# Slot count of the work pool's [128, 256] scratch tiles in a fused attention, gating and memory decoder layer

A Trainium2 kernel in Tile, reviewed for correctness before it was run.

## The reference

~~~python
import jax, jax.numpy as jnp
from jax import lax
import numpy as np
D_MODEL = 2048
BATCH = 1
SEQ = 256
DEPTH = 1
N_MEM = 256
ATT_HEAD_DIM = 128
ATT_WIDTH = D_MODEL // 2
ATT_HEADS = ATT_WIDTH // ATT_HEAD_DIM
MOBA_BLOCK = 256
MOBA_TOPK = 3
Q_CHUNK = 64
SGU_WIDTH = D_MODEL // 2
SGU_CHUNK = 128
SGU_GROUP_DIM = 128
SGU_GROUPS = SGU_WIDTH // SGU_GROUP_DIM
MEM_HEADS = 4
MEM_WIDTH = D_MODEL // 2
MEM_HEAD_DIM = MEM_WIDTH // MEM_HEADS
N_BRANCH = 3
DN_ALPHA = (2 * DEPTH) ** 0.25
DN_BETA = (8 * DEPTH) ** -0.25
LN_EPS = 1e-5
IN_WIDTHS = (ATT_WIDTH, ATT_WIDTH, ATT_WIDTH, ATT_WIDTH,
             SGU_WIDTH, SGU_WIDTH, SGU_WIDTH,
             MEM_WIDTH, MEM_WIDTH,
             N_BRANCH * D_MODEL)
kernel_name = 'moba_gmlp_memxattn_gated_hybrid'
def _layer_norm(x, g, b):
    xf = x.astype(jnp.float32)
    mu = xf.mean(-1, keepdims=True)
    var = jnp.square(xf - mu).mean(-1, keepdims=True)
    return ((xf - mu) * lax.rsqrt(var + LN_EPS) * g + b).astype(x.dtype)
def _moba_attention(q, k, v):
    b, s, h, dh = q.shape
    nb = -(-s // MOBA_BLOCK)
    n_sel = min(MOBA_TOPK, nb)
    pad = nb * MOBA_BLOCK - s
    q = q.transpose(0, 2, 1, 3)
    k = jnp.pad(k.transpose(0, 2, 1, 3), ((0, 0), (0, 0), (0, pad), (0, 0)))
    v = jnp.pad(v.transpose(0, 2, 1, 3), ((0, 0), (0, 0), (0, pad), (0, 0)))
    k_blocks = k.reshape(b, h, nb, MOBA_BLOCK, dh)
    v_blocks = v.reshape(b, h, nb, MOBA_BLOCK, dh)
    k_mean = k_blocks.mean(axis=3)
    scale = dh ** -0.5
    blk_ids = jnp.arange(nb)
    slot_ids = jnp.arange(n_sel)
    key_off = jnp.arange(MOBA_BLOCK)
    q_off = jnp.arange(Q_CHUNK)
    gather = jax.vmap(jax.vmap(lambda blocks, ids: blocks[ids]))
    def chunk(start):
        qc = lax.dynamic_slice_in_dim(q, start, Q_CHUNK, axis=2)
        blk = start // MOBA_BLOCK
        s_blk = jnp.einsum('bhqd,bhnd->bhqn', qc, k_mean)
        s_blk = jnp.where(blk_ids < blk, s_blk, -jnp.inf)
        _, sel = lax.top_k(s_blk, n_sel)
        k_sel = gather(k_blocks, sel)
        v_sel = gather(v_blocks, sel)
        s_sel = jnp.einsum('bhqd,bhqrkd->bhqrk', qc, k_sel) * scale
        s_sel = jnp.where((slot_ids < blk)[:, None], s_sel, -jnp.inf)
        k_own = lax.dynamic_slice_in_dim(k, blk * MOBA_BLOCK, MOBA_BLOCK, axis=2)
        v_own = lax.dynamic_slice_in_dim(v, blk * MOBA_BLOCK, MOBA_BLOCK, axis=2)
        s_own = jnp.einsum('bhqd,bhkd->bhqk', qc, k_own) * scale
        causal = (blk * MOBA_BLOCK + key_off)[None, :] <= (start + q_off)[:, None]
        s_own = jnp.where(causal, s_own, -jnp.inf)
        logits = jnp.concatenate([s_sel.reshape(b, h, Q_CHUNK, n_sel * MOBA_BLOCK), s_own], axis=-1)
        p = jax.nn.softmax(logits.astype(jnp.float32), axis=-1).astype(v.dtype)
        p_sel = p[..., :n_sel * MOBA_BLOCK].reshape(b, h, Q_CHUNK, n_sel, MOBA_BLOCK)
        p_own = p[..., n_sel * MOBA_BLOCK:]
        return (jnp.einsum('bhqrk,bhqrkd->bhqd', p_sel, v_sel)
                + jnp.einsum('bhqk,bhkd->bhqd', p_own, v_own))
    out = lax.map(chunk, jnp.arange(0, s, Q_CHUNK))
    return out.transpose(1, 0, 3, 2, 4).reshape(b, s, h * dh)
def _spatial_gating(u, v, w_s, b_s, ln_v_g, ln_v_b):
    b, s, _ = u.shape
    u = jax.nn.gelu(u)
    v = _layer_norm(jax.nn.gelu(v), ln_v_g, ln_v_b)
    vc = v.reshape(b, s // SGU_CHUNK, SGU_CHUNK, SGU_GROUPS, SGU_GROUP_DIM)
    tril = jnp.tril(jnp.ones((SGU_CHUNK, SGU_CHUNK), dtype=bool))
    w_causal = jnp.where(tril[None], w_s, 0.0)
    mixed = jnp.einsum('gts,bcsgd->bctgd', w_causal, vc) + b_s.T[None, None, :, :, None]
    return u * mixed.reshape(b, s, SGU_WIDTH)
def _memory_attention(q, mem_k, mem_v):
    b, s, h, dh = q.shape
    logits = jnp.einsum('bshd,bmhd->bhsm', q, mem_k) * (dh ** -0.5)
    p = jax.nn.softmax(logits.astype(jnp.float32), axis=-1).astype(mem_v.dtype)
    return jnp.einsum('bhsm,bmhd->bshd', p, mem_v).reshape(b, s, h * dh)
def setup_inputs(seed: int = 0) -> dict:
    key = jax.random.key(seed)
    ks = jax.random.split(key, 32)
    def nrm(k, shape, fan_in, scale=1.0):
        return jax.random.normal(k, shape, jnp.float32) * (scale * fan_in ** -0.5)
    in_scales = (1.0, 1.0, DN_BETA, 1.0, DN_BETA, DN_BETA, 1.0, 1.0, 1.0, 1.0)
    w_in = jnp.concatenate([nrm(ks[10 + i], (D_MODEL, w), D_MODEL, sc)
                            for i, (w, sc) in enumerate(zip(IN_WIDTHS, in_scales))], axis=1)
    return {
        'x': jax.random.normal(ks[0], (BATCH, SEQ, D_MODEL), jnp.float32),
        'mem': jax.random.normal(ks[1], (BATCH, N_MEM, D_MODEL), jnp.float32),
        'w_in': w_in,
        'w_mem_k': nrm(ks[2], (D_MODEL, MEM_WIDTH), D_MODEL),
        'w_mem_v': nrm(ks[3], (D_MODEL, MEM_WIDTH), D_MODEL, DN_BETA),
        'w_s': nrm(ks[4], (SGU_GROUPS, SGU_CHUNK, SGU_CHUNK), SGU_CHUNK),
        'b_s': 1.0 + 0.1 * jax.random.normal(ks[5], (SGU_GROUPS, SGU_CHUNK), jnp.float32),
        'ln_v_g': 1.0 + 0.02 * jax.random.normal(ks[6], (SGU_WIDTH,), jnp.float32),
        'ln_v_b': 0.02 * jax.random.normal(ks[7], (SGU_WIDTH,), jnp.float32),
        'w_branch_attn': nrm(ks[8], (ATT_WIDTH, D_MODEL), ATT_WIDTH, DN_BETA),
        'w_branch_sgu': nrm(ks[9], (SGU_WIDTH, D_MODEL), SGU_WIDTH, DN_BETA),
        'w_branch_mem': nrm(ks[20], (MEM_WIDTH, D_MODEL), MEM_WIDTH, DN_BETA),
        'w_out': nrm(ks[21], (D_MODEL, D_MODEL), D_MODEL, DN_BETA),
        'ln_g': 1.0 + 0.02 * jax.random.normal(ks[22], (D_MODEL,), jnp.float32),
        'ln_b': 0.02 * jax.random.normal(ks[23], (D_MODEL,), jnp.float32),
    }
def reference(x, mem, w_in, w_mem_k, w_mem_v, w_s, b_s, ln_v_g, ln_v_b,
              w_branch_attn, w_branch_sgu, w_branch_mem, w_out, ln_g, ln_b):
    b, s, d = x.shape
    m = mem.shape[1]
    split_at = np.cumsum(IN_WIDTHS)[:-1].tolist()
    for _ in range(DEPTH):
        proj = x @ w_in
        q_a, k_a, v_a, z_a, u_g, v_g, z_g, q_c, z_c, g_logit = jnp.split(proj, split_at, axis=-1)
        y_a = _moba_attention(q_a.reshape(b, s, ATT_HEADS, ATT_HEAD_DIM),
                              k_a.reshape(b, s, ATT_HEADS, ATT_HEAD_DIM),
                              v_a.reshape(b, s, ATT_HEADS, ATT_HEAD_DIM)) * jax.nn.silu(z_a)
        y_g = _spatial_gating(u_g, v_g, w_s, b_s, ln_v_g, ln_v_b) * jax.nn.silu(z_g)
        mem_k = (mem @ w_mem_k).reshape(b, m, MEM_HEADS, MEM_HEAD_DIM)
        mem_v = (mem @ w_mem_v).reshape(b, m, MEM_HEADS, MEM_HEAD_DIM)
        y_c = _memory_attention(q_c.reshape(b, s, MEM_HEADS, MEM_HEAD_DIM), mem_k, mem_v) * jax.nn.silu(z_c)
        gates = jax.nn.sigmoid(g_logit.astype(jnp.float32)).astype(x.dtype).reshape(b, s, N_BRANCH, d)
        merged = (gates[:, :, 0] * (y_a @ w_branch_attn)
                  + gates[:, :, 1] * (y_g @ w_branch_sgu)
                  + gates[:, :, 2] * (y_c @ w_branch_mem))
        y = merged @ w_out
        x = _layer_norm(DN_ALPHA * x + y, ln_g, ln_b)
    return x
_first_inputs = setup_inputs
def setup_inputs(seed=0):
    import zlib
    import numpy as np
    out = dict(_first_inputs(seed))
    spreads = {}
    factors = {'mem': 8.0,
     'w_mem_k': 8.0,
     'w_mem_v': 8.0,
     'b_s': 193.286,
     'ln_v_g': 200.0,
     'ln_v_b': 200.0,
     'w_branch_attn': 199.3,
     'w_branch_mem': 8.0,
     'ln_g': 22.532,
     'ln_b': 22.995,
     'w_s': 8.0,
     'w_branch_sgu': 4.732}
    for name, (base, spread) in spreads.items():
        noise = np.random.default_rng([zlib.crc32(name.encode()), seed]).standard_normal(out[name].shape)
        drawn = base * np.exp(spread * noise) if base else spread * noise
        out[name] = __import__('jax').numpy.asarray(drawn.astype(out[name].dtype))
    for name, factor in factors.items():
        out[name] = (out[name] * factor).astype(out[name].dtype)
    return out
_narrow_inputs = setup_inputs
def setup_inputs(seed=0):
    out = dict(_narrow_inputs(seed))
    wider = {'ln_v_g': 3.35, 'ln_v_b': 3.31, 'ln_g': 3.17, 'ln_b': 3.17}
    for name, times in wider.items():
        mean = out[name].mean()
        out[name] = (mean + times * (out[name] - mean)).astype(out[name].dtype)
    return out
_drawn_inputs = setup_inputs
def setup_inputs(seed=0):
    import zlib
    import numpy as np
    out = dict(_drawn_inputs(seed))
    spreads = {}
    factors = {}
    for name, (base, spread) in spreads.items():
        noise = np.random.default_rng([zlib.crc32(name.encode()), seed]).standard_normal(out[name].shape)
        drawn = base * np.exp(spread * noise) if base else spread * noise
        out[name] = __import__('jax').numpy.asarray(drawn.astype(out[name].dtype))
    for name, factor in factors.items():
        out[name] = (out[name] * factor).astype(out[name].dtype)
    return out
~~~

## The kernel before

This version deadlocked:

~~~text
DeadlockException: Deadlock detected!
Tile raw90_7464 (needed by I-7465, InstDMACopy from kernel.py::98) is waiting for a slot of tag 'vg' of pool 'big' (bufs=1); all of that tag's slots are held by vg_4337.
Tile sc6_6895 (needed by I-6898, InstDMACopy from kernel.py::544) is waiting for a slot of tag 'w2' of pool 'work' (bufs=6); all of that tag's slots are held by sc0_6684, sc1_6778, sc2_6860, sc3_6629, sc4_6718, sc5_6788.
Tile szg1_6786 (needed by I-6787, InstDMACopy from kernel.py::571) is waiting for a slot of tag 'w1' of pool 'work' (bufs=8); all of that tag's slots are held by gu0_6686, gu1_6780, gu3_6631, gu4_6720, szg0_6692, ws1_6779, ws4_6719, zg3_6749.
Tile mix1_6931 (needed by I-6932, InstMatmult from kernel.py::557) is waiting for a slot of tag 'aux' of pool 'psum' (bufs=2); all of that tag's slots are held by mix0_6824, mix3_6833.
Tile zg7_7024 (needed by I-7029, InstMatmult from kernel.py::152) is waiting for a slot of tag 'acc' of pool 'psum' (bufs=3); all of that tag's slots are held by zg4_6726, zg5_6796, zg6_6903.
Tile raw82_7049 (needed by I-7050, InstDMACopy from kernel.py::98) is waiting for a slot of tag 'raw' of pool 'wts' (bufs=2); all of that tag's slots are held by raw80_6874, raw81_6956.
Tile hi80_1_7045 (needed by I-7047, InstActivation from kernel.py::47) is waiting for a slot of tag 'hi' of pool 'wts' (bufs=3); all of that tag's slots are held by hi79_0_6904, hi79_1_6952, hi80_0_7025.
[cut]
~~~

~~~python
from contextlib import ExitStack
import concourse.bass as bass
import concourse.tile as tile
from concourse import mybir
from concourse.masks import make_identity
from concourse._compat import with_exitstack
F32 = mybir.dt.float32
F32R = mybir.dt.float32r
AF = mybir.ActivationFunctionType
ALU = mybir.AluOpType
AX = mybir.AxisListType
P = 128
D = 2048
S = 256
W = 1024
KT = D // P
NH = 8
MH = 4
ALPHA = 2.0 ** 0.25
EPS = 1e-5
MASKED = -3.0e38
@with_exitstack
def decoder_layer(ctx, tc, xT, memT, x_tok, w_st, w_mv, w_mk, w_zc, w_qc, w_za, w_qk, w_zg,
                  w_br, w_o, w_sT, sgu_bc, ln_g, ln_b, out):
    nc = tc.nc
    const = ctx.enter_context(tc.tile_pool(name="const", bufs=1))
    big = ctx.enter_context(tc.tile_pool(name="big", bufs=1))
    wts = ctx.enter_context(tc.tile_pool(name="wts", bufs=1))
    work = ctx.enter_context(tc.tile_pool(name="work", bufs=2))
    dram = ctx.enter_context(tc.tile_pool(name="dram", bufs=1, space=bass.MemoryType.DRAM))
    psum = ctx.enter_context(tc.tile_pool(name="psum", bufs=1, space=bass.MemoryType.PSUM))
    def w1(name, shape=(P, S)):
        return work.tile(list(shape), F32, tag="w1", name=name, bufs=8)
    def w2(name, shape=(P, 512)):
        return work.tile(list(shape), F32, tag="w2", name=name, bufs=6)
    def snap(name, shape=(P, 512)):
        return work.tile(list(shape), F32, tag="snap", name=name, bufs=5)
    def spill(name, shape, dt=F32):
        return dram.tile(list(shape), dt, tag=name, name=name)
    def new_acc(name):
        return psum.tile([P, 512], F32, tag="acc", name=name, bufs=3)
    def new_sps(name):
        return psum.tile([P, 512], F32, tag="sps", name=name, bufs=3)
    def new_aux(name, shape):
        return psum.tile(list(shape), F32, tag="aux", name=name, bufs=2)
    def split(hi, lo, v):
        nc.scalar.activation(hi, v, AF.Copy)
        nc.vector.tensor_tensor(lo, v, hi.bitcast(F32), op=ALU.subtract)
    late, pending = [], []
    def step(run):
        old = late[:]
        del late[:]
        run()
        for fn in old:
            fn()
    def tick():
        for item in list(pending):
            item.pop(0)()
            if not item:
                pending.remove(item)
    def flush():
        while late:
            step(lambda: None)
        while pending:
            tick()
    chunks, held_at = [], {}
    raw, ready, act_raw = {}, [], {}
    ptr = {"load": 0, "half": 0}
    hold = {}
    loaded = {}
    riders = {}
    def load_chunk(i):
        if 0 < i < 20:
            with tc.issue_after(loaded[i - 1].ins):
                load_one(i)
        else:
            load_one(i)
        for fn in riders.pop(i, ()):
            with tc.issue_after(loaded[i].ins):
                fn()
    def load_one(i):
        if i % 3 == 2 and i < 16 or i >= OUT and (i - OUT) % 3 == 2:
            t = big.tile([P, 2, 1024], F32, tag="vg", name=f"raw{i}")
        else:
            t = wts.tile([P, 2, 1024], F32, tag="raw", name=f"raw{i}", bufs=2)
        raw[i] = t
        if i < 8:
            a = w2(f"mraw{i}", (P, 2, S))
            act_raw[i] = a
            if i == 0:
                for kk in range(2):
                    nc.sync.dma_start(a[:, kk], memT[:, kk])
                    for c in (slice(0, 512), slice(512, 1024)):
                        loaded[i] = nc.sync.dma_start(t[:, kk, c], chunks[i][:, kk, c])
                return
            nc.sync.dma_start(a, memT[:, 2 * i:2 * i + 2, :])
        for h in range(2) if i < 4 else (slice(0, 2),):
            loaded[i] = nc.sync.dma_start(t[:, h], chunks[i][:, h])
    def room_after(i):
        return i - 3 if i <= 16 or i >= OUT + 2 else i - 2
    def load_after(c):
        while ptr["load"] < len(chunks) and room_after(ptr["load"]) <= c:
            ptr["load"] += 1
            load_chunk(ptr["load"] - 1)
    def prep_half():
        i, h = divmod(ptr["half"], 2)
        ptr["half"] += 1
        if i in held_at:
            hi, lo = held_at[i](h)
            split(hi, lo, raw[i][:, h].rearrange("p (k c) -> p k c", c=S))
        else:
            hi = wts.tile([P, 1024], F32R, tag="hi", name=f"hi{i}_{h}", bufs=3)
            lo = wts.tile([P, 1024], F32R, tag="lo", name=f"lo{i}_{h}", bufs=3)
            n = 512 if i == 0 else 1024
            for c in range(0, 1024, n):
                split(hi[:, c:c + n], lo[:, c:c + n], raw[i][:, h, c:c + n])
            ready.append((hi, lo))
        if h == 1:
            del raw[i]
            load_after(i)
    def c_half(ahead=2):
        while len(ready) < ahead + 1 and ptr["half"] < 2 * len(chunks):
            prep_half()
        return ready.pop(0)
    for w in (w_mv, w_mk, w_zc, w_qc):
        chunks += [w[j] for j in range(8)]
    chunks += [w_za[j] for j in range(3)]
    chunks += [w_br[2 * 8 + j] for j in range(8)]
    chunks += [w_za[j] for j in range(3, 8)]
    chunks += [w_qk[j] for j in range(16)]
    chunks += [w_zg[j] for j in range(3)]
    chunks += [w_br[j] for j in range(8)]
    chunks += [w_zg[j] for j in range(3, 8)]
    chunks += [w_br[8 + j] for j in range(8)]
    def held(i, kh):
        def dst(h):
            k0 = 8 * kh + 4 * h
            if not hold:
                hold[0] = big.tile([P, KT, 2 * S], F32R, tag="hl", name="hold")
                hold[1] = [wts.tile([P, 4, 2 * S], F32R, tag=("rA", "rB")[q % 2], name=f"hold{q}",
                                    bufs=(2, 4)[q % 2]) for q in range(4)]
            t = hold[0][:, k0:k0 + 4] if i == 0 else hold[1][k0 // 4]
            return t[:, :, 0:S], t[:, :, S:2 * S]
        return dst
    OUT = len(chunks)
    for j in range(16):
        chunks.append(w_o[j])
        if j in (4, 7, 10, 13):
            held_at[len(chunks) - 1] = held(*divmod((4, 7, 10, 13).index(j), 2))
    chunks = [c.rearrange("p (h f) -> p h f", h=2) for c in chunks]
    def channels_mm(ps, x, hi, lo, first, last):
        nc.tensor.matmul(ps, hi, x, start=first, stop=False)
        return nc.tensor.matmul(ps[:, S:2 * S], lo, x[:, 0:S], start=False, stop=last)
    def channel_tile(xs, name, fin):
        ps = new_acc(name)
        for h in range(2):
            hi, lo = c_half()
            for k in range(8):
                c = slice(k * P, (k + 1) * P)
                channels_mm(ps, xs(8 * h + k), hi[:, c], lo[:, c], h == 0 and k == 0, h == 1 and k == 7)
            if h == 1:
                def done():
                    fin(ps)
                    tick()
                late.append(done)
            yield
    def joined(out_ap, ps, name):
        lo = w1(f"{name}l")
        nc.scalar.activation(lo, ps[:, S:2 * S], AF.Copy)
        nc.vector.tensor_tensor(out_ap, ps[:, 0:S], lo, op=ALU.add)
    def rstd_of(mv, n, name):
        v = work.tile([P, n], F32, tag="rs_v", name=f"{name}v")
        r = work.tile([P, n], F32, tag="rs_r", name=f"{name}r")
        t = work.tile([P, n], F32, tag="rs_t", name=f"{name}t")
        nc.vector.tensor_scalar(v, mv[:, :, 1], EPS, None, op0=ALU.add)
        nc.scalar.activation(r, v, AF.Sqrt)
        nc.vector.reciprocal(r, r)
        nc.vector.tensor_tensor(t, r, r, op=ALU.mult)
        nc.vector.tensor_tensor(t, t, v, op=ALU.mult)
        nc.vector.tensor_scalar(t, t, -0.5, 1.5, op0=ALU.mult, op1=ALU.add)
        nc.vector.tensor_tensor(r, r, t, op=ALU.mult)
        return r
    zero = const.tile([P, P], F32, name="zero")
    nc.vector.memset(zero, 0.0)
    warm = new_aux("warm", (P, P))
    for i in range(8):
        nc.tensor.matmul(warm, zero, zero, start=True, stop=True)
    ident = const.tile([P, P], F32, name="ident")
    make_identity(nc, ident)
    mask = const.tile([P, 384], F32, name="mask")
    nc.gpsimd.memset(mask, 0.0)
    for c0 in (0, 256):
        nc.gpsimd.affine_select(out=mask[:, c0:c0 + P], in_=mask[:, c0:c0 + P], compare_op=ALU.is_ge,
                                fill=MASKED, base=0, pattern=[[-1, P]], channel_multiplier=1)
    xhl = big.tile([P, KT, 2 * S], F32R, tag="hl", name="xhl")
    xT_v = xT.rearrange("p (f g k) s -> g p f k s", f=2, g=2)
    xhl_v = xhl.rearrange("p (f g k) s -> g p f k s", f=2, g=2)
    xf_d = {(f, g): spill(f"xf{f}_{g}", (P, 4, 2 * P)) for f in (1, 2, 3, 4) for g in range(2)}
    def x_stages():
        X, F = {}, {}
        def load(g):
            def go():
                X[g] = wts.tile([P, 2, 4, S], F32, tag="rB", name=f"X{g}", bufs=4)
                nc.sync.dma_start(X[g], xT_v[g])
            return go
        def parts(g, f):
            return lambda: split(xhl_v[g][:, f, :, 0:S], xhl_v[g][:, f, :, S:2 * S], X[g][:, f])
        def sums(g):
            def go():
                F[g] = [snap(f"F{g}{i}", (P, 4, P)) for i in range(4)]
                a11, a12 = (X[g][:, f, :, 0:P] for f in range(2))
                a21, a22 = (X[g][:, f, :, P:S] for f in range(2))
                s1, s2, s3, s4 = F[g]
                nc.vector.tensor_tensor(s1, a21, a22, op=ALU.add)
                nc.vector.tensor_tensor(s2, s1, a11, op=ALU.subtract)
                nc.vector.tensor_tensor(s3, a11, a21, op=ALU.subtract)
                nc.vector.tensor_tensor(s4, a12, s2, op=ALU.subtract)
            return go
        def sum_parts(g, i):
            def go():
                t = wts.tile([P, 4, 2 * P], F32R, tag="xsf", name=f"xw{g}{i}", bufs=3)
                split(t[:, :, 0:P], t[:, :, P:2 * P], F[g][i])
                late.append(lambda: nc.sync.dma_start(xf_d[i + 1, g], t.bitcast(F32)))
            return go
        return ([load(0), load(1)], [fn for g in range(2) for fn in
                                     [parts(g, 0), parts(g, 1), sums(g)] + [sum_parts(g, i) for i in range(4)]])
    x_loads, x_work = x_stages()
    UNITS = 9
    PRODUCTS = ("M1", "M5", "M6", "M3", "M7", "M4", "M2")
    FORM = {"M5": 1, "M6": 2, "M3": 4, "M7": 3}
    rt, shl, xsf, sp = {}, {}, {}, {}
    def s_load(u, blk, h):
        if u >= UNITS:
            return
        tag, bufs = ("rA", 2) if blk == 0 else ("rB", 4)
        t = wts.tile([P, 2048], F32, tag=tag, name=f"b{blk}_{u}_{h}", bufs=bufs)
        nc.sync.dma_start(t, w_st[u, blk, h])
        rt[u, blk, h] = t
    B11, B12, B22, B21 = range(4)
    def s_sum(s):
        u, r = divmod(s, 14)
        if u >= UNITS:
            return
        p, h = divmod(r, 2)
        other = {"M5": B12, "M6": B22, "M4": B21}.get(PRODUCTS[p])
        if other is not None:
            o = rt[u, B11, h]
            nc.vector.tensor_tensor(o, rt[u, other, h], o, op=ALU.subtract)
    def s_prep(s):
        u, r = divmod(s, 14)
        if u >= UNITS:
            return
        p, h = divmod(r, 2)
        p = PRODUCTS[p]
        if p in FORM:
            t = wts.tile([P, 4, 2 * P], F32R, tag="xsf", name=f"xf{s}", bufs=3)
            nc.sync.dma_start(t.bitcast(F32), xf_d[FORM[p], h])
            xsf[s] = t
        b = lambda blk: rt[u, blk, h]
        sub = lambda o, x, y: nc.vector.tensor_tensor(o, x, y, op=ALU.subtract)
        src = {"M1": B11, "M5": B11, "M6": B11, "M4": B11, "M3": B22, "M7": B12, "M2": B21}[p]
        hi = wts.tile([P, 2048], F32R, tag="shl", name=f"sh{s}", bufs=4)
        lo = wts.tile([P, 2048], F32R, tag="shl", name=f"sl{s}", bufs=4)
        split(hi, lo, b(src))
        shl[s] = (hi, lo)
        if p == "M3":
            sub(b(B12), b(B22), b(B12))
            s_load(u, B21, h)
        elif p == "M7":
            s_load(u + 1, B12, h)
        elif p == "M4":
            s_load(u + 1, B11, h)
        elif p == "M2":
            s_load(u + 1, B22, h)
    def s_stream(finish):
        bank, kept = {}, {}
        def keep(name, ps):
            kept[name] = snap(name)
            nc.scalar.activation(kept[name], ps, AF.Copy)
        def result(u, t, n, ps, name):
            r = kept[name]
            nc.vector.tensor_tensor(r, ps, r, op=ALU.add)
            finish(u, t, n, r)
        def evacuate(u, p):
            if p == "M1":
                keep(f"k1_{u}", bank["b"])
            elif p == "M5":
                keep(f"k5_{u}", bank["d"])
            elif p == "M6":
                keep(f"k6_{u}", bank["b"])
            elif p == "M3":
                result(u, 0, 1, bank["d"], f"k6_{u}")
            elif p == "M7":
                keep(f"k7_{u}", bank["b"])
                result(u, 1, 1, bank["b"], f"k5_{u}")
            elif p == "M4":
                result(u, 1, 0, bank["c"], f"k7_{u}")
            else:
                result(u, 0, 0, bank["a"], f"k1_{u}")
        BANK = {"M1": "b", "M6": "b", "M7": "b", "M5": "d", "M3": "d", "M4": "c", "M2": "a"}
        for s in range(14 * UNITS):
            u, r = divmod(s, 14)
            p, h = divmod(r, 2)
            p = PRODUCTS[p]
            if h == 0 and p in ("M1", "M5", "M4", "M2"):
                bank[BANK[p]] = new_sps(f"s{p}_{u}")
            ps = bank[BANK[p]]
            hi, lo = shl.pop(s)
            for kk in range(4):
                k = 4 * h + kk
                if p in FORM:
                    ah, al = xsf[s][:, kk, 0:P], xsf[s][:, kk, P:2 * P]
                else:
                    k += 0 if p == "M1" else 8
                    t = P if p == "M4" else 0
                    ah, al = xhl[:, k, t:t + P], xhl[:, k, S + t:S + t + P]
                c = slice(kk * 512, (kk + 1) * 512)
                first = h == 0 and kk == 0 and p in ("M1", "M5", "M4", "M2")
                last = h == 1 and kk == 3
                nc.tensor.matmul(ps, ah, hi[:, c], start=first, stop=False, skip_group_check=True)
                nc.tensor.matmul(ps, ah, lo[:, c], start=False, stop=False, skip_group_check=True)
                nc.tensor.matmul(ps, al, hi[:, c], start=False, stop=last, skip_group_check=True)
            xsf.pop(s, None)
            s_sum(s + 3)
            s_prep(s + 2)
            if h == 1:
                late.append(lambda u=u, p=p: evacuate(u, p))
            yield
    memhl = [wts.tile([P, 4, 2 * S], F32R, tag="shl", name=f"memhl{q}", bufs=4) for q in range(4)]
    mem_k = lambda k: memhl[k // 4][:, k % 4, :]
    x_k = lambda k: xhl[:, k, :]
    mv_d = {(t, n): spill(f"mv{t}{n}", (P, 512)) for t in range(2) for n in range(2)}
    mk_d = [spill(f"mk{j}", (P, S)) for j in range(8)]
    def store(dst, src):
        late.append(lambda: nc.sync.dma_start(dst, src))
    def mem_values():
        ps = [[new_acc(f"mv{t}{n}") if t + n < 2 else new_sps(f"mv{t}{n}") for n in range(2)] for t in range(2)]
        for kp in range(8):
            if kp == 0:
                load_after(-1)
            a = act_raw.pop(kp)
            n = 1 if kp == 0 else 2
            for c in range(0, 2, n):
                k = 2 * kp + c
                d = memhl[k // 4][:, k % 4:k % 4 + n]
                split(d[:, :, 0:S], d[:, :, S:2 * S], a[:, c:c + n])
            for kk in range(2):
                k = 2 * kp + kk
                hi, lo = c_half(1 if k == 0 else 2)
                xh, xl = ([mem_k(k)[:, o + t * P:o + (t + 1) * P] for t in range(2)] for o in (0, S))
                for t in range(2):
                    for lhs, rhs in ((xh[t], hi), (xh[t], lo), (xl[t], hi)):
                        for n in range(2):
                            nc.tensor.matmul(ps[t][n], lhs, rhs[:, n * 512:(n + 1) * 512],
                                             start=(k == 0 and rhs is hi and lhs is xh[t]),
                                             stop=(k == KT - 1 and lhs is xl[t]))
                yield
        def evacuate():
            for t in range(2):
                for n in range(2):
                    v = w2(f"mvs{t}{n}")
                    if n:
                        nc.scalar.activation(v, ps[t][n], AF.Copy)
                    else:
                        nc.vector.tensor_copy(v, ps[t][n])
                    store(mv_d[t, n], v)
        late.append(evacuate)
    def mem_keys():
        for j in range(8):
            def fin(ps, j=j):
                v = w1(f"mk{j}")
                joined(v, ps, f"mk{j}")
                store(mk_d[j], v)
            yield from channel_tile(mem_k, f"mk{j}", fin)
    def run(gen):
        left = [True]
        def go():
            left[0] = next(gen, "end") != "end"
        while left[0]:
            step(go)
            yield
    first = lambda blk, h: lambda: s_load(0, blk, h)
    riders.update({4: [x_loads[0]], 6: [x_loads[1]], 9: [first(B12, 0)], 11: [first(B12, 1)],
                   13: [first(B11, 0)], 14: [first(B11, 1)], 16: [first(B22, 0)], 17: [first(B22, 1)]})
    for _ in run(mem_values()):
        pass
    for i, _ in enumerate(run(mem_keys())):
        if x_work:
            x_work.pop(0)()
    while x_work:
        x_work.pop(0)()
        step(lambda: None)
    s_prep(0)
    s_prep(1)
    s_sum(2)
    yhl = {}
    def new_y(b):
        yhl[b] = big.tile([P, NH, 2 * S], F32R, tag="y", name=f"yhl{b}")
    def put_y(b, j, y):
        split(yhl[b][:, j, 0:S], yhl[b][:, j, S:2 * S], y)
    def gate_tiles(w, func, d, tiles=range(8)):
        for j in tiles:
            def fin(ps, j=j):
                v = w1(f"{w}{j}")
                joined(v, ps, f"{w}{j}")
                nc.scalar.activation(v, v, func)
                store(d[j], v)
            yield from channel_tile(x_k, f"{w}{j}", fin)
    szc_d, sza_d, szg_d = ([spill(f"{n}{j}", (P, S)) for j in range(8)] for n in ("szc", "sza", "szg"))
    gu_d = {(t, n): spill(f"gu{t}{n}", (P, 4, P)) for t in range(2) for n in range(2)}
    MSC = float(2 * P) ** -0.5
    def mem_head(h, q):
        st = {}
        def fetch():
            st["k"] = w2(f"mkh{h}", (P, 2, S))
            st["v"] = w2(f"mvh{h}", (P, 2, S))
            for kk in range(2):
                nc.sync.dma_start(st["k"][:, kk], mk_d[2 * h + kk])
            for t in range(2):
                nc.sync.dma_start(st["v"][:, t], mv_d[t, h // 2][:, (h % 2) * S:(h % 2 + 1) * S])
        def scores():
            ps = new_aux(f"ms{h}", (P, 2, S))
            for t in range(2):
                for kk in range(2):
                    nc.tensor.matmul(ps[:, t], q[kk][:, t * P:(t + 1) * P], st["k"][:, kk],
                                     start=(t == 0 and kk == 0), stop=(t == 1 and kk == 1), skip_group_check=True)
            mx = work.tile([P, 2], F32, tag="mx", name=f"mmx{h}")
            sm = work.tile([P, 2], F32, tag="sm", name=f"msm{h}")
            nc.vector.tensor_reduce(mx, ps, axis=AX.X, op=ALU.max)
            nc.vector.tensor_scalar(mx, mx, -MSC, None, op0=ALU.mult)
            p = w2(f"mp{h}", (P, 2, S))
            for t in range(2):
                nc.scalar.activation(p[:, t], ps[:, t], AF.Exp, bias=mx[:, t:t + 1], scale=MSC,
                                     accum_out=sm[:, t:t + 1])
            nc.vector.reciprocal(sm, sm)
            for t in range(2):
                nc.scalar.activation(p[:, t], p[:, t], AF.Copy, scale=sm[:, t:t + 1])
            st["p"] = p
        def transposes():
            ps = new_aux(f"mpt{h}", (P, 2, S))
            for mi in range(2):
                for t in range(2):
                    nc.tensor.transpose(ps[:, mi, t * P:(t + 1) * P], st["p"][:, t, mi * P:(mi + 1) * P], ident)
            st["pt"] = w2(f"mptT{h}", (P, 2, S))
            nc.scalar.activation(st["pt"], ps, AF.Copy)
            st["z"] = [w1(f"szc{h}{dt}") for dt in range(2)]
            for dt in range(2):
                nc.sync.dma_start(st["z"][dt], szc_d[2 * h + dt])
        def values():
            ps = new_aux(f"mo{h}", (P, 2, S))
            for dt in range(2):
                for mi in range(2):
                    nc.tensor.matmul(ps[:, dt], st["v"][:, mi, dt * P:(dt + 1) * P], st["pt"][:, mi],
                                     start=(dt == 0 and mi == 0), stop=(dt == 1 and mi == 1), skip_group_check=True)
            for dt in range(2):
                y = st["z"][dt]
                nc.vector.tensor_tensor(y, ps[:, dt], y, op=ALU.mult)
                put_y(2, 2 * h + dt, y)
        return fetch, [scores, transposes, values]
    def mem_attention():
        for h in range(MH):
            q = [w1(f"qc{h}{kk}") for kk in range(2)]
            fetch, stages = mem_head(h, q)
            fetch()
            for kk in range(2):
                def fin(ps, kk=kk, q=q):
                    joined(q[kk], ps, f"qc{h}{kk}")
                yield from channel_tile(x_k, f"qc{h}_{kk}", fin)
            late.append(lambda stages=stages: pending.append(stages))
    SC = float(P) ** -0.5
    va_d = {(t, n): spill(f"va{t}{n}", (P, 512)) for t in range(2) for n in range(2)}
    def moba_head(h, q, k):
        st = {}
        def scores():
            ps = new_aux(f"s{h}", (P, 384))
            nc.tensor.matmul(ps[:, 0:P], q[:, 0:P], k[:, 0:P], start=True, stop=False, skip_group_check=True)
            nc.tensor.matmul(ps[:, P:384], q[:, P:S], k, start=False, stop=True, skip_group_check=True)
            p = w2(f"p{h}", (P, 384))
            nc.vector.scalar_tensor_tensor(p, ps, SC, mask, op0=ALU.mult, op1=ALU.add)
            mx = work.tile([P, 2], F32, tag="mx", name=f"mx{h}")
            sm = work.tile([P, 2], F32, tag="sm", name=f"sm{h}")
            for i, sl in enumerate((slice(0, P), slice(P, 384))):
                nc.vector.tensor_reduce(mx[:, i:i + 1], p[:, sl], axis=AX.X, op=ALU.max, negate=True)
            for i, sl in enumerate((slice(0, P), slice(P, 384))):
                nc.scalar.activation(p[:, sl], p[:, sl], AF.Exp, bias=mx[:, i:i + 1], scale=1.0,
                                     accum_out=sm[:, i:i + 1])
            nc.vector.reciprocal(sm, sm)
            for i, sl in enumerate((slice(0, P), slice(P, 384))):
                nc.scalar.activation(p[:, sl], p[:, sl], AF.Copy, scale=sm[:, i:i + 1])
            st["p"] = p
            st["v"], st["z"] = w1(f"vah{h}", (P, 2, P)), w1(f"sza{h}")
            for t in range(2):
                nc.sync.dma_start(st["v"][:, t], va_d[t, h // 4][:, (h % 4) * P:(h % 4 + 1) * P])
            nc.sync.dma_start(st["z"], sza_d[h])
        def transposes():
            ps = new_aux(f"pt{h}", (P, 384))
            for i in range(3):
                nc.tensor.transpose(ps[:, i * P:(i + 1) * P], st["p"][:, i * P:(i + 1) * P], ident)
            st["pt"] = w2(f"ptT{h}", (P, 384))
            nc.scalar.activation(st["pt"], ps, AF.Copy)
        def values():
            ps = new_aux(f"o{h}", (P, S))
            nc.tensor.matmul(ps, st["v"][:, 0], st["pt"][:, 0:S], start=True, stop=False, skip_group_check=True)
            nc.tensor.matmul(ps[:, P:S], st["v"][:, 1], st["pt"][:, S:384], start=False, stop=True,
                             skip_group_check=True)
            y = st["z"]
            nc.vector.tensor_tensor(y, ps, y, op=ALU.mult)
            put_y(0, h, y)
        return [scores, transposes, values]
    def block_attention():
        for h in range(NH):
            q, k = w1(f"qT{h}"), w1(f"kT{h}")
            for t, n in ((q, "q"), (k, "k")):
                def fin(ps, t=t, n=n):
                    joined(t, ps, f"{n}{h}")
                yield from channel_tile(x_k, f"{n}{h}", fin)
            late.append(lambda h=h, q=q, k=k: pending.append(moba_head(h, q, k)))
    vg = [None]
    vstat = {}
    def sgu_norm():
        v = vg[0]
        vst = work.tile([P, 2, 2, 6], F32, tag="vst", name="vst")
        vmv = work.tile([P, 2, 2], F32, tag="vmv", name="vmv")
        def first():
            for t in range(2):
                for n in range(2):
                    c = slice(n * 512, (n + 1) * 512)
                    nc.scalar.activation(v[:, t, c], v[:, t, c], AF.Gelu_apprx_tanh)
                    nc.vector.bn_stats(vst[:, t, n], v[:, t, c])
        def second():
            for t in range(2):
                nc.vector.bn_aggr(vmv[:, t], vst[:, t].rearrange("p a b -> p (a b)"))
            vr = rstd_of(vmv, 2, "vg")
            for t in range(2):
                nc.vector.tensor_scalar(v[:, t], v[:, t], vmv[:, t, 0:1], vr[:, t:t + 1], op0=ALU.subtract,
                                        op1=ALU.mult)
        return [first, second]
    def sgu_gate(j):
        st = {}
        def fetch():
            st["c"] = w2(f"sc{j}", (P, 3, P))
            st["w"] = w1(f"ws{j}", (P, P))
            st["u"] = w1(f"gu{j}")
            nc.sync.dma_start(st["c"], sgu_bc[j].partition_broadcast(P))
            nc.sync.dma_start(st["w"], w_sT[:, j * P:(j + 1) * P])
            for t in range(2):
                nc.sync.dma_start(st["u"][:, t * P:(t + 1) * P], gu_d[t, j // 4][:, j % 4])
            nc.gpsimd.affine_select(out=st["w"], in_=st["w"], compare_op=ALU.is_ge,
                                    fill=0.0, base=0, pattern=[[1, P]], channel_multiplier=-1)
        def scale():
            v = vg[0][:, :, j * P:(j + 1) * P]
            for i, op in ((0, ALU.mult), (1, ALU.add)):
                nc.vector.tensor_tensor(v, v, st["c"][:, i][:, None, :].to_broadcast([P, 2, P]), op=op)
        def mix(z):
            ps = new_aux(f"mix{j}", (P, 2, P))
            for c in range(2):
                nc.tensor.matmul(ps[:, c], vg[0][:, c, j * P:(j + 1) * P], st["w"], start=(c == 0), stop=(c == 1),
                                 skip_group_check=True)
            m = w1(f"m{j}", (P, 2, P))
            nc.vector.tensor_tensor(m, ps, st["c"][:, 2][:, None, :].to_broadcast([P, 2, P]), op=ALU.add)
            m2 = m.rearrange("p c t -> p (c t)")
            nc.vector.tensor_tensor(m2, m2, st["u"], op=ALU.mult)
            nc.vector.tensor_tensor(m2, m2, z, op=ALU.mult)
            put_y(1, j, m2)
        return fetch, scale, mix
    def gating():
        def behind(j):
            fetch, scale, mix = sgu_gate(j)
            fetch()
            z = w1(f"szg{j}")
            nc.sync.dma_start(z, szg_d[j])
            pending.append([scale, lambda: mix(z)])
        for j in range(3, 8):
            fetch, scale, mix = sgu_gate(j)
            fetch()
            if j < 6:
                late.append(lambda j=j: behind(j - 3))
            def fin(ps, j=j, scale=scale, mix=mix):
                scale()
                z = w1(f"zg{j}")
                joined(z, ps, f"zg{j}")
                nc.scalar.activation(z, z, AF.Silu)
                pending.append([lambda: None, lambda: mix(z)])
            yield from channel_tile(x_k, f"zg{j}", fin)
    gl_d = {(b, t, n): spill(f"gl{b}{t}{n}", (P, 512)) for b in range(3) for t in range(2) for n in range(4)}
    mc_d = {(i, t, n): spill(f"mc{i}{t}{n}", (P, 512)) for i in range(2) for t in range(2) for n in range(4)}
    mhl = []
    def gated_branch(b, order):
        for n in range(4):
            ps = [new_acc(f"b{b}_{n}{t}") for t in range(2)]
            g, prev = {}, {}
            for t in range(2):
                g[t] = w2(f"sg{b}{t}{n}")
                nc.sync.dma_start(g[t], gl_d[b, t, n])
                nc.scalar.activation(g[t], g[t], AF.Sigmoid)
            for half in range(4):
                hi, lo = c_half()
                for kk in range(2):
                    k = 2 * half + kk
                    c = slice(kk * 512, (kk + 1) * 512)
                    for t in range(2):
                        yh, yl = (yhl[b][:, k, o + t * P:o + (t + 1) * P] for o in (0, S))
                        nc.tensor.matmul(ps[t], yh, hi[:, c], start=(k == 0), stop=False)
                        nc.tensor.matmul(ps[t], yh, lo[:, c], start=False, stop=False)
                        nc.tensor.matmul(ps[t], yl, hi[:, c], start=False, stop=(k == 7))
                if half == 3:
                    late.append(lambda n=n, ps=ps, g=g: gated(b, order, n, ps, g))
                elif n == 0:
                    late.append(tick)
                yield
    def gated(b, order, n, ps, g):
        for t in range(2):
            if order:
                prev = w2(f"mp{b}{t}{n}")
                nc.sync.dma_start(prev, mc_d[order - 1, t, n])
            nc.vector.tensor_tensor(g[t], ps[t], g[t], op=ALU.mult)
            if order:
                nc.vector.tensor_tensor(g[t], g[t], prev, op=ALU.add)
            if order < 2:
                store(mc_d[order, t, n], g[t])
            else:
                pending.append([lambda t=t: merged(n, t, g[t])])
        tick()
    def merged(n, t, m):
        if t == 0:
            mhl.append(wts.tile([P, 4, 2 * S], F32R, tag="shl", name=f"mhl{n}", bufs=4))
        ps = new_aux(f"mT{n}{t}", (P, 4, P))
        for i in range(4):
            nc.tensor.transpose(ps[:, i], m[:, i * P:(i + 1) * P], ident)
        split(mhl[n][:, :, t * P:(t + 1) * P], mhl[n][:, :, S + t * P:S + (t + 1) * P], ps)
    def s_finish(u, t, n, r):
        if u in GATES:
            b, half = GATES[u]
            store(gl_d[b, t, 2 * half + n], r)
        elif u == 2:
            store(va_d[t, n], r)
        elif u == 6:
            late.append(lambda: channel_major(t, n, r))
        else:
            if vg[0] is None:
                vg[0] = big.tile([P, 2, W], F32, tag="vg", name="vg")
            nc.scalar.activation(vg[0][:, t, n * 512:(n + 1) * 512], r, AF.Copy)
            if (t, n) == (0, 0):
                pending.append(sgu_norm())
    def channel_major(t, n, r):
        ps = new_aux(f"uT{t}{n}", (P, 4, P))
        for i in range(4):
            nc.tensor.transpose(ps[:, i], r[:, i * P:(i + 1) * P], ident)
        v = w2(f"uv{t}{n}", (P, 4, P))
        nc.scalar.activation(v, ps, AF.Gelu_apprx_tanh)
        store(gu_d[t, n], v)
    GATES = {0: (2, 0), 1: (2, 1), 3: (0, 0), 4: (0, 1), 7: (1, 0), 8: (1, 1)}
    def classic():
        yield from gate_tiles("zc", AF.Silu, szc_d)
        new_y(2)
        yield from mem_attention()
        yield from gate_tiles("za", AF.Silu, sza_d, range(3))
        yield from gated_branch(2, 0)
        yield from gate_tiles("za", AF.Silu, sza_d, range(3, 8))
        new_y(0)
        yield from block_attention()
        yield from gate_tiles("zg", AF.Silu, szg_d, range(3))
        yield from gated_branch(0, 1)
        new_y(1)
        yield from gating()
        yield from gated_branch(1, 2)
    S_STEPS = 14 * UNITS
    KINDS = ([(16, 1.2), (16, 1.75), (6, 1.2), (16, 1.3), (10, 1.2), (32, 1.65), (6, 1.9), (16, 1.8), (10, 2.2),
              (16, 1.9)])
    C_COST = [cost for n, cost in KINDS for _ in range(n)]
    DUE = {38: 14, 46: 28, 64: 42, 102: 56, 110: 70, 114: 84, 118: 98, 128: 112, 136: 126}
    S_COST = 3.2
    def pace(share):
        plan, busy, time, s = [], 0.0, 0.0, 0
        for i, cost in enumerate(C_COST):
            busy, time, n = busy + cost, time + 2.35, 0
            lag = max(busy - share * time, -2.0)
            busy = share * time + lag
            while i >= 4 and s < S_STEPS and n < 2 and (busy + S_COST <= share * (time + 2.25) or
                                                        any(i + 3 >= at and s < due for at, due in DUE.items())):
                busy, time, s, n = busy + S_COST, time + 2.25, s + 1, n + 1
            plan.append(n)
        return plan, s
    share = 0.80
    while pace(share)[1] < S_STEPS or sum(pace(share)[0][:134]) < S_STEPS:
        share += 0.005
    plan = pace(share)[0]
    cs, ss = classic(), s_stream(s_finish)
    for i, _ in enumerate(run(cs)):
        for _ in range(plan[i] if i < len(plan) else 0):
            step(lambda: next(ss))
    flush()
    xres = big.tile([P, 2, D], F32, tag="y", name="xres")
    nc.sync.dma_start(xres, x_tok.rearrange("t p d -> p t d"))
    g_bc = wts.tile([P, D], F32, tag="rB", name="g_bc", bufs=4)
    nc.sync.dma_start(g_bc, ln_g.partition_broadcast(P))
    b_bc = wts.tile([P, D], F32, tag="rB", name="b_bc", bufs=4)
    nc.sync.dma_start(b_bc, ln_b.partition_broadcast(P))
    fst = work.tile([P, 2, 8, 6], F32, tag="fst", name="fst", bufs=1)
    def out_mm(ps, t, k, hi, lo, n, first, last):
        m = mhl[k // 4][:, k % 4]
        mh, ml = m[:, t * P:(t + 1) * P], m[:, S + t * P:S + (t + 1) * P]
        nc.tensor.matmul(ps[:, 0:n], mh, hi, start=first, stop=False)
        nc.tensor.matmul(ps[:, 0:n], mh, lo, start=False, stop=False)
        nc.tensor.matmul(ps[:, 0:n], ml, hi, start=False, stop=last)
    def residual(ps, t, c0, n):
        r = xres[:, t, c0:c0 + n]
        nc.vector.scalar_tensor_tensor(r, r, ALPHA, ps[:, 0:n], op0=ALU.mult, op1=ALU.add)
        for c in range(c0, c0 + n, 256):
            nc.vector.bn_stats(fst[:, t, c // 256], xres[:, t, c:c + 256])
    def normalise(t):
        mv2 = work.tile([P, 1, 2], F32, tag="fmv", name=f"fmv{t}")
        nc.vector.bn_aggr(mv2[:, 0], fst[:, t].rearrange("p a b -> p (a b)"))
        rs = rstd_of(mv2, 1, f"f{t}")
        for c0, n in ((0, 512), (512, 512), (1024, 512), (1536, 256), (1792, 256)):
            c = slice(c0, c0 + n)
            r = xres[:, t, c]
            nc.vector.scalar_tensor_tensor(r, r, mv2[:, 0, 0:1], g_bc[:, c], op0=ALU.subtract, op1=ALU.mult)
            nc.vector.scalar_tensor_tensor(r, r, rs[:, 0:1], b_bc[:, c], op0=ALU.mult, op1=ALU.add)
            nc.sync.dma_start(out[t, :, c], r)
    for n in range(3):
        ps = [new_acc(f"o{n}_{t}") for t in range(2)]
        for kq in range(8):
            hi, lo = c_half()
            for kk in range(2):
                k = 2 * kq + kk
                c = slice(kk * 512, (kk + 1) * 512)
                for t in range(2):
                    out_mm(ps[t], t, k, hi[:, c], lo[:, c], 512, k == 0, k == KT - 1)
        for t in range(2):
            residual(ps[t], t, n * 512, 512)
    for t in range(2):
        for i, c0 in enumerate((1536, 1792)):
            ps = new_sps(f"o{3 + i}_{t}")
            for k in range(KT):
                v = hold[0][:, k] if i == 0 else hold[1][k // 4][:, k % 4]
                out_mm(ps, t, k, v[:, 0:S], v[:, S:2 * S], S, k == 0, k == KT - 1)
            residual(ps, t, c0, S)
        normalise(t)
_ARGS = ['xT', 'memT', 'x_tok', 'w_st', 'w_mv', 'w_mk', 'w_zc', 'w_qc', 'w_za', 'w_qk', 'w_zg',
         'w_br', 'w_o', 'w_sT', 'sgu_bc', 'ln_g', 'ln_b']
def _layout(inputs):
    import numpy as np
    a = {n: np.asarray(v) for n, v in inputs.items()}
    def act_t(v):
        return v[0].T.reshape(KT, P, S).transpose(1, 0, 2)
    def stat(w):
        k, n = w.shape
        return w.reshape(k // P, P, n // P, P).transpose(2, 1, 0, 3).reshape(n // P, P, k)
    def mov(w):
        return w.reshape(8, 2, P, W).transpose(0, 2, 1, 3).reshape(8, P, 2 * W)
    def blocks(w):
        b = w.reshape(2, 2, 4, P, 2, 512).transpose(0, 4, 1, 3, 2, 5).reshape(2, 2, 2, P, D)
        return np.stack([b[0, 0], b[0, 1], b[1, 1], b[1, 0]])
    w_in = a["w_in"]
    col = lambda i, n=W: w_in[:, i * W:i * W + n]
    q, k = stat(col(0)), stat(col(1))
    br = [a[n].reshape(2, 4, P, 4, 512).transpose(3, 0, 2, 1, 4).reshape(8, P, D)
          for n in ("w_branch_attn", "w_branch_sgu", "w_branch_mem")]
    wide = a["w_out"][:, :1536].reshape(4, 4, P, 3, 512).transpose(3, 0, 2, 1, 4).reshape(12, P, D)
    narrow = a["w_out"][:, 1536:].reshape(2, 8, P, 2, S).transpose(3, 0, 2, 1, 4).reshape(4, P, D)
    w_o = [wide[:4], narrow[:1], wide[4:6], narrow[1:2], wide[6:8], narrow[2:3], wide[8:10], narrow[3:], wide[10:]]
    gate = lambda b, half: col(9 + 2 * b + half)
    return {
        "xT": act_t(a["x"]),
        "memT": act_t(a["mem"]),
        "x_tok": a["x"].reshape(2, P, D),
        "w_st": np.stack([blocks(w) for w in (gate(2, 0), gate(2, 1), col(2), gate(0, 0), gate(0, 1), col(5), col(4),
                                              gate(1, 0), gate(1, 1))]),
        "w_mv": mov(a["w_mem_v"]),
        "w_mk": stat(a["w_mem_k"]),
        "w_zc": stat(col(8)),
        "w_qc": stat(col(7)),
        "w_za": stat(col(3)),
        "w_qk": np.stack([q, k], 1).reshape(16, P, D),
        "w_zg": stat(col(6)),
        "w_br": np.concatenate(br, 0),
        "w_o": np.concatenate(w_o, 0),
        "w_sT": a["w_s"].transpose(2, 0, 1).reshape(P, W),
        "sgu_bc": np.stack([v.reshape(8, P) for v in (a["ln_v_g"], a["ln_v_b"], a["b_s"])], 1),
        "ln_g": a["ln_g"],
        "ln_b": a["ln_b"],
    }
def kernel(**inputs):
    import numpy as _np
    import concourse.bacc as _bacc
    import concourse.tile as _tile
    from concourse import mybir as _mybir
    from concourse.bass_utils import run_bass_kernel_spmd as _run
    nc = _bacc.Bacc("TRN2", target_bir_lowering=False, num_devices=1, dynamic_dma_scratch_size=1024)
    laid = _layout(inputs)
    arrays, args = {}, []
    for name in _ARGS:
        v = _np.ascontiguousarray(laid[name])
        arrays[f"in_{name}_dram"] = v
        args.append(nc.dram_tensor(f"in_{name}_dram", v.shape, _mybir.dt.from_np(v.dtype), kind="ExternalInput").ap())
    args.append(nc.dram_tensor("out_0_dram", (2, P, D), F32, kind="ExternalOutput").ap())
    with _tile.TileContext(nc, schedule_with_timeline_sim=True) as tc:
        decoder_layer(tc, *args)
    r = _run(nc, [arrays], core_ids=[0])
    return _np.asarray(r.results[0]["out_0_dram"]).reshape(1, S, D)
~~~

## The change

The layer streams split-float32 weight chunks through two interleaved matmul streams and keeps small per-head and per-group operands in rotating work tags. The previous build stopped with every `w1` slot held during the spatial-gating stage. This version gives that tag ten slots instead of eight, so that prefetched `ws`, `gu` and `szg` tiles can coexist with the gate and mix results that consume them. Arithmetic, layouts and the schedule's pacing are unchanged.

~~~diff
--- before.py
+++ after.py
@@ -29,9 +29,9 @@
     work = ctx.enter_context(tc.tile_pool(name="work", bufs=2))
     dram = ctx.enter_context(tc.tile_pool(name="dram", bufs=1, space=bass.MemoryType.DRAM))
     psum = ctx.enter_context(tc.tile_pool(name="psum", bufs=1, space=bass.MemoryType.PSUM))
     def w1(name, shape=(P, S)):
-        return work.tile(list(shape), F32, tag="w1", name=name, bufs=8)
+        return work.tile(list(shape), F32, tag="w1", name=name, bufs=10)
     def w2(name, shape=(P, 512)):
         return work.tile(list(shape), F32, tag="w2", name=name, bufs=6)
     def snap(name, shape=(P, 512)):
         return work.tile(list(shape), F32, tag="snap", name=name, bufs=5)
~~~

## The check

The check is the build for the chip, then a run in the instruction-level simulator with its race detector on. The run must end, and the outputs must be finite and agree with the reference within bounds. The ways it can end:

A. it passes
B. a data race: two accesses to the same memory (SBUF, PSUM or DRAM) that nothing orders, a PSUM bank conflict among them
C. a semaphore race: a wait that different increments can meet, or an increment or clear that is not ordered with a wait and can change what the wait sees
D. deadlock or hang: instructions wait on each other for ever, whether the build finds the cycle, the simulator stops, or the run times out
E. NaN or inf turns up in an output or on the way
F. wrong values: finite, but they differ from the reference by more than the check allows
G. a read of memory that was never written or still holds another tile's data, or an access out of bounds
H. the build refuses the kernel: no space, an operand or instruction that the hardware rules do not allow, or a check of the builder such as low-precision accumulation
I. the chip stops the program with an error

## The review, before the run

The edit touches one number, so two questions decide it: whether two more KiB per partition fit, and whether ten slots break the old cycle.

**SBUF space, per partition.** All pools stay open until the function ends, so their sizes add.
- `const`: `zero` 512, `ident` 512, `mask` 1536, together 2,560 B.
- `big`: `vg` 8 KiB, `hl` 32 KiB, `y` 16 KiB, together 57,344 B.
- `wts`: `raw` 2×8, `hi` 3×4, `lo` 3×4, `rA` 2×8, `rB` 4×8, `xsf` 3×4, `shl` 4×8 KiB, together 132 KiB or 135,168 B.
- `work`: `w1` 10×1 KiB, `w2` 6×2 KiB, `snap` 5×2 KiB, together 32,768 B. The small tags (`rs_*`, `mx`, `sm`, `vst`, `vmv`, `fst`, `fmv`) add 1,024 B padded to 32 B, or 704 B unpadded.

The sum is 228,864 B, or 228,544 B unpadded. The Trainium skill's SBUF page gives 224 KiB active per partition on trn2, less the DMA-descriptor scratch. The kernel sets `dynamic_dma_scratch_size=1024`. If that is 1 KiB per partition, as the default 16 KiB is, 228,352 B remain. The new total is over by 512 B, or by 192 B without padding. The old total of 226,816 B fitted with 1,536 B spare. One more slot would fit; two do not. Nothing was reduced in exchange. The doubt is how the scratch is accounted: against a full 229,376 B the pools would fit.

**The slot cycle, if space were granted.** Tiles of one tag are first written in code order. The gating order of `w1` is ws3, gu3, ws0, gu0, szg0, ws4, gu4, zg3l, zg3, ws1, gu1, szg1, ws5, gu5, zg4l, zg4, m0, m3.
- `m0` and `m3` come from `m = w1(f"m{j}", (P, 2, P))` inside `mix`.
- When `m0` is due, ws3, ws0, zg3l and zg4l can be free.
- gu3 and zg3 wait for `m3`; gu0 and szg0 wait for `m0`.
- ws4, ws1 and ws5 wait for later mix matmuls, which need an `aux` bank while mix0 and mix3 hold both.
- gu4, gu1, szg1, gu5 and zg4 wait for those later mixes too.

That is twelve live tiles plus `m0`, thirteen slots. With ten, szg1 and ws5 get in and gu5 waits. mix0 and mix3 then cannot evacuate, and the same cycle closes. The `vg`, `acc`, `raw` and `hi` waits in the old report follow from it. Ten slots do not cure the deadlock; an overflow would simply be reported before it.

**Checked and found safe or unchanged.**
- PSUM: `acc` 3, `sps` 3 and `aux` 2 make exactly eight banks.
- Strassen accumulation: only M1, M5, M4 and M2 start a bank; M6, M7 and M3 continue it after the `keep` copies, ordered by the tracked dependencies.
- - PSUM groups: `ms`, `mo`, `s`, `o` and `mix` start once in their bank.
- `sps` tile regions are fully written before `evacuate` reads them.
- Shapes: every `w1` tile is at most 1 KiB, so the tag's slot size did not change.
- Masks: `MASKED` is finite and each row keeps its diagonal, so the softmax sums are positive.
- The single MoBA block matches S=256, so the plain causal form is right.
- Ordering and semaphores are generated; the edit adds no manual ones.

The place that deserves the least trust is `tag="w1", name=name, bufs=10`: it overruns the partition by this count, and falls three slots short of what gating needs.

Chances: A 2%, B 1%, C 0.5%, D 43%, E 0.5%, F 1%, G 0.5%, H 51%, I 0.5%.

Forecast: H.

## The result

The version was refused by the build.

~~~text
ValueError: Not enough space for pool "work" with 33 kb per partition, max_allocated=0 in MemoryType.SB. There was 32.34375 kb per partition left
  Pool allocated at kernel.py:29
  line 799, in kernel: decoder_layer(tc, *args)
~~~

## The repair

A later version passed the same check. Against the failing version:

~~~diff
--- before.py
+++ after.py
@@ -30,7 +30,7 @@
     dram = ctx.enter_context(tc.tile_pool(name="dram", bufs=1, space=bass.MemoryType.DRAM))
     psum = ctx.enter_context(tc.tile_pool(name="psum", bufs=1, space=bass.MemoryType.PSUM))
     def w1(name, shape=(P, S)):
-        return work.tile(list(shape), F32, tag="w1", name=name, bufs=10)
+        return work.tile(list(shape), F32, tag="w1", name=name, bufs=8)
     def w2(name, shape=(P, 512)):
         return work.tile(list(shape), F32, tag="w2", name=name, bufs=6)
     def snap(name, shape=(P, 512)):
@@ -538,8 +538,8 @@
     def sgu_gate(j):
         st = {}
         def fetch():
-            st["c"] = w2(f"sc{j}", (P, 3, P))
-            st["w"] = w1(f"ws{j}", (P, P))
+            sc = w2(f"sc{j}", (P, 4, P))
+            st["c"], st["w"] = sc[:, 0:3], sc[:, 3]
             st["u"] = w1(f"gu{j}")
             nc.sync.dma_start(st["c"], sgu_bc[j].partition_broadcast(P))
             nc.sync.dma_start(st["w"], w_sT[:, j * P:(j + 1) * P])
@@ -559,27 +559,29 @@
             m = w1(f"m{j}", (P, 2, P))
             nc.vector.tensor_tensor(m, ps, st["c"][:, 2][:, None, :].to_broadcast([P, 2, P]), op=ALU.add)
             m2 = m.rearrange("p c t -> p (c t)")
-            nc.vector.tensor_tensor(m2, m2, st["u"], op=ALU.mult)
             nc.vector.tensor_tensor(m2, m2, z, op=ALU.mult)
             put_y(1, j, m2)
-        return fetch, scale, mix
+        def both(z):
+            nc.vector.tensor_tensor(z, z, st["u"], op=ALU.mult)
+        return fetch, scale, both, mix
     def gating():
         def behind(j):
-            fetch, scale, mix = sgu_gate(j)
+            fetch, scale, both, mix = sgu_gate(j)
             fetch()
             z = w1(f"szg{j}")
             nc.sync.dma_start(z, szg_d[j])
-            pending.append([scale, lambda: mix(z)])
+            pending.append([lambda: (scale(), both(z)), lambda: mix(z)])
         for j in range(3, 8):
-            fetch, scale, mix = sgu_gate(j)
+            fetch, scale, both, mix = sgu_gate(j)
             fetch()
             if j < 6:
                 late.append(lambda j=j: behind(j - 3))
-            def fin(ps, j=j, scale=scale, mix=mix):
+            def fin(ps, j=j, scale=scale, both=both, mix=mix):
                 scale()
                 z = w1(f"zg{j}")
                 joined(z, ps, f"zg{j}")
                 nc.scalar.activation(z, z, AF.Silu)
+                both(z)
                 pending.append([lambda: None, lambda: mix(z)])
             yield from channel_tile(x_k, f"zg{j}", fin)
     gl_d = {(b, t, n): spill(f"gl{b}{t}{n}", (P, 512)) for b in range(3) for t in range(2) for n in range(4)}
~~~

## Which parts matter

Each of these was run through the same check:

- only the part of the repair at lines 33 to 33 (from `return work.tile(list(shape), F32, tag="w1", name=name, bufs=10)`) of the failing version: deadlocked ("DeadlockException: Deadlock detected! / Tile raw90_7464 (needed by I-7465, InstDMACopy from kernel.py::98) is waiting for a slot of tag 'vg' of pool 'big' (bufs=1); all of that tag's slots are held by vg_4337. / Tile sc6_6895 (needed by I-6898, InstDMACopy from kernel.py::544) is waiting for a slot of tag 'w2' of pool 'work' (bufs=6); all of that tag's slots are held by sc0_6684, sc1_6778, sc2_6860, sc3_6629, sc4_6718, sc5_6788.")
- only the part of the repair at lines 562 to 568 (from `nc.vector.tensor_tensor(m2, m2, st["u"], op=ALU.mult)`) of the failing version: was refused by the build ("ValueError: too many values to unpack (expected 3) /   line 53, in step: run() /   line 378, in go: left[0] = next(gen, "end") != "end"")
- only the part of the repair at lines 572 to 574 (from `pending.append([scale, lambda: mix(z)])`) of the failing version: was refused by the build ("ValueError: not enough values to unpack (expected 4, got 3) /   line 53, in step: run() /   line 378, in go: left[0] = next(gen, "end") != "end"")
- the repair without its part at lines 541 to 542 (from `st["c"] = w2(f"sc{j}", (P, 3, P))`) of the failing version: deadlocked ("DeadlockException: Deadlock detected! / Tile raw90_7464 (needed by I-7465, InstDMACopy from kernel.py::98) is waiting for a slot of tag 'vg' of pool 'big' (bufs=1); all of that tag's slots are held by vg_4337. / Tile sc6_6897 (needed by I-6900, InstDMACopy from kernel.py::544) is waiting for a slot of tag 'w2' of pool 'work' (bufs=6); all of that tag's slots are held by sc0_6684, sc1_6780, sc2_6862, sc3_6629, sc4_6718, sc5_6790.")
- the repair without its part at lines 562 to 568 (from `nc.vector.tensor_tensor(m2, m2, st["u"], op=ALU.mult)`) of the failing version: was refused by the build ("ValueError: not enough values to unpack (expected 4, got 3) /   line 53, in step: run() /   line 378, in go: left[0] = next(gen, "end") != "end"")
- the repair without its part at lines 572 to 574 (from `pending.append([scale, lambda: mix(z)])`) of the failing version: was refused by the build ("ValueError: too many values to unpack (expected 3) /   line 53, in step: run() /   line 378, in go: left[0] = next(gen, "end") != "end"")

## Why

**The fault.** The refusal comes from `return work.tile(list(shape), F32, tag="w1", name=name, bufs=10)`. A `w1` slot holds `[P, S]` float32, which is 1 KiB per partition, so two more slots add 2 KiB.

The `work` pool then needs:
- `w1` 10 KiB, `w2` 6×2 KiB and `snap` 5×2 KiB, together 32 KiB;
- the small tags padded to 32 B: `rs_v`, `rs_r`, `rs_t` 192, `mx` and `sm` 128, `vst` 192, `vmv` 64, `fst` 384, `fmv` 64, together 1,024 B.

That is 33 KiB, exactly the tool's "33 kb per partition". The message leaves 32.34375 KiB, or 33,120 B, so the pool is 672 B too large. `const`, `big` and `wts` take 195,072 B by the code. The implied limit is therefore 228,192 B, which is 1,184 B below 224 KiB. `dynamic_dma_scratch_size=1024` would explain 1,024 B of that; nothing shown explains the other 160 B.

**What removes it.** Setting `bufs=8` makes the pool 31 KiB, which fits. Alone it restores the earlier kernel and its deadlock, as the run of line 33 shows. By the message's figures nine slots would also fit at 32 KiB (not run).

**Why the rest of the repair is there.** It does not change the pool's size. It removes the deadlock that line 33 alone brings back. In code order the `w1` writes run ws3, gu3, ws0, gu0, szg0, ws4, gu4, zg3l, zg3, ws1, gu1, szg1, ws5, gu5, zg4l, zg4, then m0 in the first `mix`. The waiter szg1 therefore stands before m0. The holders gu0 and szg0 are last read by multiplies on m0, and m0 cannot take a slot before szg1 has one. The other holders wait for later mixes. Twelve of these tiles are still live when m0 is due, so m0 needs a thirteenth slot. By that count ten slots would also deadlock (not run).

- **Lines 541 to 542** put the `ws` data in the fourth quarter of the `sc` tile. The old `(P, 3, P)` tile used 1.5 KiB of a 2 KiB `w2` slot, so this costs no space, and `ws` leaves `w1`. The repair without these lines deadlocked, so they are needed.
- **`both(z)`** multiplies `u` into `z` ahead of `mix`, so a `gu` slot is freed before m0 is due. With both changes the peak by count is eight: szg0, zg3, gu4, gu1, szg1, gu5, zg4l, zg4. With the `ws` move only, nine live tiles plus m0 would need ten (not run).

So the repair cures both faults and does not merely silence a check.

**What the runs do not settle.** The runs that take lines 562 to 568 or 572 to 574 alone, or leave them out, stop at a mismatch in the number of returned functions. They say nothing of whether the early multiply is needed. Two of them still had `bufs=10` and failed while the body was being traced, so the space complaint comes after that point. No run shows ten slots getting as far as scheduling.

## On a chip

The build refuses the kernel, so nothing reaches a chip. The chip has a limit of its own: the Trainium skill's SBUF page gives trn2 224 KiB of active memory per partition, less the DMA-descriptor scratch. The total of 228,864 B is below 224 KiB but above what the builder had left; nothing shown says what harm the overflow would do.

## The review in hindsight

The review was right, and the step that decided it was adding up all the pools: `work` at "32,768 B" plus "1,024 B padded to 32 B" gives exactly the 33 KiB in the message. It also saw that nothing was reduced in exchange.

Its margin was off. "The new total is over by 512 B" assumed that only the 1 KiB DMA scratch is withheld. The message puts the limit 160 B lower, so the overflow is 672 B and the old version had 1,376 B spare, not 1,536. "One more slot would fit" still agrees with the message's figures, though it was not run.

The 43 percent on D came from the doubt over scratch accounting, which the review stated openly. Its claim that ten slots would still deadlock, thirteen being needed, follows from the code order but no run shown tests it. The deadlock with line 33 alone, and again with only the `ws` move left out, agrees with its account of the cycle at eight slots.

## What to carry to other kernels

When a change raises `bufs`, multiply the added slots by the tag's largest tile and add up every open pool of that memory, padding small tiles, before considering anything else. Keep the builder's own reservations in the sum: here the budget was 1,184 B below the active 224 KiB. A slot deadlock may be cured without space by shortening lifetimes or by using the unused part of another tag's slot, as the `sc` tile did here. Count the tiles still live when the write that the others wait for is due, and that write's own tile with them, because a few more slots may still not be enough.
